# A change to a kernel

A Trainium2 kernel in raw Bass. Each change is traced through the code before it is run; then its result is given, and at the end why.

## The inputs

From the reference program:

~~~python
D_MODEL = 1024
BATCH = 1
SEQ = 1024
DEPTH = 1
EPS = 1e-6
D_CONV = D_MODEL // 2
CONV_K = 3
HEAD_DIM = 64
N_HEADS = (D_MODEL // 2) // HEAD_DIM
N_KV_HEADS = 2
GQA_GROUP = N_HEADS // N_KV_HEADS
D_ATTN = N_HEADS * HEAD_DIM
D_KV = N_KV_HEADS * HEAD_DIM
WINDOW = 128
BLK = 128
D_MIX = D_CONV + D_ATTN
D_IN_PROJ = 3 * D_CONV + D_ATTN + 2 * D_KV
N_EXPERTS = 64
TOP_K = 8
N_GROUPS = 8
TOPK_GROUPS = 4
D_EXPERT = D_MODEL // 4
ROUTED_SCALE = 2.5
MOE_BLK = 128
kernel_name = "hymba_conv_swa_sink_alibi_moe_block"
_drawn_inputs = setup_inputs
def setup_inputs(seed: int = 0) -> dict:
    key = jax.random.key(seed)
    ks = jax.random.split(key, 20)
    f32 = jnp.float32
    nrm = lambda k, shape, scale: jax.random.normal(k, shape, f32) * scale
    gain = lambda k, shape: 1.0 + 0.02 * jax.random.normal(k, shape, f32)
    L = DEPTH
    return {
        "x": jax.random.normal(ks[0], (BATCH, SEQ, D_MODEL), f32),
        "mix_norm_w": gain(ks[1], (L, D_MODEL)),
        "w_in": nrm(ks[2], (L, D_MODEL, D_IN_PROJ), D_MODEL ** -0.5),
        "conv_w": nrm(ks[3], (L, CONV_K, D_CONV), CONV_K ** -0.5),
        "q_norm_w": gain(ks[4], (L, HEAD_DIM)),
        "k_norm_w": gain(ks[5], (L, HEAD_DIM)),
        "sinks": nrm(ks[6], (L, N_HEADS), 0.5),
        "conv_out_norm_w": gain(ks[7], (L, D_CONV)),
        "attn_out_norm_w": gain(ks[8], (L, D_ATTN)),
        "w_out": nrm(ks[9], (L, D_MIX, D_MODEL), D_MIX ** -0.5),
        "ffn_norm_w": gain(ks[10], (L, D_MODEL)),
        "w_router": nrm(ks[11], (L, D_MODEL, N_EXPERTS), D_MODEL ** -0.5),
        "router_bias": nrm(ks[12], (L, N_EXPERTS), 0.01),
        "w_exp_gate": nrm(ks[13], (L, N_EXPERTS, D_MODEL, D_EXPERT), D_MODEL ** -0.5),
        "w_exp_up": nrm(ks[14], (L, N_EXPERTS, D_MODEL, D_EXPERT), D_MODEL ** -0.5),
        "w_exp_down": nrm(ks[15], (L, N_EXPERTS, D_EXPERT, D_MODEL), D_EXPERT ** -0.5),
        "w_sh_gate": nrm(ks[16], (L, D_MODEL, D_EXPERT), D_MODEL ** -0.5),
        "w_sh_up": nrm(ks[17], (L, D_MODEL, D_EXPERT), D_MODEL ** -0.5),
        "w_sh_down": nrm(ks[18], (L, D_EXPERT, D_MODEL), D_EXPERT ** -0.5),
    }
def setup_inputs(seed=0):
    import zlib
    import numpy as np
    out = dict(_drawn_inputs(seed))
    spreads = {}
    factors = {}
    for name, (base, spread) in spreads.items():
        noise = np.random.default_rng([zlib.crc32(name.encode()), seed]).standard_normal(out[name].shape)
        drawn = base * np.exp(spread * noise) if base else spread * noise
        out[name] = __import__('jax').numpy.asarray(drawn.astype(out[name].dtype))
    for name, factor in factors.items():
        out[name] = (out[name] * factor).astype(out[name].dtype)
    return out
~~~

## The kernel

This version passes the check below. Parts that the changes do not touch are left out, as marked.

~~~python
from contextlib import ExitStack
import concourse.bass as bass
from concourse import mybir
F32 = mybir.dt.float32
BF16 = mybir.dt.bfloat16
I32 = mybir.dt.int32
ALU = mybir.AluOpType
ACT = mybir.ActivationFunctionType
AX = mybir.AxisListType
P = 128
EPS = 1e-6
BIG = 1e30
SCALE_ROUTED = 2.5
class Tile:
    def __init__(self, t):
        self.t, self.par, self.buf, self.use = t, t % 2, (t + 1) % 3, t // 3 + 1
        self.rows = slice(t * P, (t + 1) * P)
def hymba_moe(nc, x, mix_norm_w, w_in, conv_w, q_norm_w, k_norm_w, sinks, conv_out_norm_w, attn_out_norm_w,
              w_out, ffn_norm_w, w_router, router_bias, w_exp_gate, w_exp_up, w_exp_down, w_sh_gate, w_sh_up,
              w_sh_down, out):
    S, D = x.shape[1], x.shape[2]
# ... lines 22 to 31 left out
    NG, TOPG, TOPK = 8, 4, 8
    EG = NE // NG
    NT = S // P
    KT = D // P
# ... lines 36 to 38 left out
    JMAX = S * TOPK // P + NE // 2
    JT = JMAX + 6
    MIN_JOBS = S * TOPK // P
    NSLOT = 4
    NSH = NT - 2
# ... lines 44 to 49 left out
    with ExitStack() as ctx:
# ... lines 51 to 61 left out
        psW = ctx.enter_context(nc.psum_tensor("psW", [P, 4, 512], F32))
# ... lines 63 to 143 left out
        jobrow = sb("jobrow", [JMAX, 6])
        jobrow_i = sb("jobrow_i", [JMAX, 2], I32)
# ... lines 146 to 173 left out
        n_jobs = sb("n_jobs", [P, 10], I32)
# ... lines 175 to 198 left out
        s_pv = sem("pv")
        s_proj = sem("proj")
        s_proj_out = sem("proj_out")
        s_logits = sem("logits")
        s_position = sem("position")
        s_outproj = sem("outproj")
        s_qk_norm = sem("qk_norm")
        s_qkT = sem("qkT")
        s_soft = sem("soft")
        s_exps = sem("exps")
        s_pT_ready = sem("pT_ready")
        s_o_norm = sem("o_norm")
        s_yc_sq = sem("yc_sq")
        s_ya_sq = sem("ya_sq")
        s_yc_rms = sem("yc_rms")
        s_ya_rms = sem("ya_rms")
        s_yc_scaled = sem("yc_scaled")
        s_ya_scaled = sem("ya_scaled")
        s_yT_ready = sem("yT_ready")
        s_u_ready = sem("u_ready")
        s_conv = sem("conv")
        s_x1_ready = sem("x1_ready")
        s_x1_sq = sem("x1_sq")
        s_xn_ready = sem("xn_ready")
        s_xnT_ready = sem("xnT_ready")
        s_sigm = sem("sigm")
        s_route = sem("route")
        s_pos_ready = sem("pos_ready")
        s_pre_pe = sem("pre_pe")
        s_post = sem("post")
        s_post_pe = sem("post_pe")
        s_n_jobs = sem("n_jobs_ready")
        s_slots = sem("slots")
        s_jobrow_pe = sem("jobrow_pe")
        s_jobrow = sem("jobrow_ready")
        s_tab_t = sem("tab_t")
        s_tab = sem("tab")
        s_sc_tab = sem("sc_tab")
        s_xg_t = sem("xg_t")
        s_gu = sem("gu")
        s_silu = sem("silu")
        s_h_ready = sem("h_ready")
        s_th = sem("th")
        s_hT_ready = sem("hT_ready")
        s_down = sem("down")
        s_y_ready = sem("y_ready")
        s_xT_ready = sem("xT_ready")
        s_idx_cp = sem("idx_cp")
        s_added = [sem("added_out"), sem("added_x1")]
        s_merged = sem("merged")
        s_zero_st = sem("zero_st")
        s_ab = sem("ab_added")
        s_late = sem("late_ready")
        s_late_st = sem("late_st")
        ab_ld = [sem(f"ab_ld{b}") for b in range(2)]
        s_jobs_ld = sem("jobs_ld")
        s_gu_copy = sem("gu_copy")
        s_dn_copy = sem("dn_copy")
        s_x_sq = sem("x_sq")
        x_ld = [sem(f"x_ld{b}") for b in range(3)]
        g_ld = [sem(f"g_ld{b}") for b in range(2)]
        r_ld = [sem(f"xT_ld{b}") for b in range(NT)]
        sh_st = [sem(f"sh_st{b}") for b in range(2)]
        win_ld = [sem(f"win_ld_{g}") for g in ("c", "h", "b", "q", "kv")]
        gu_ld = [sem(f"gu_ld{b}") for b in range(NSLOT)]
        dn_ld = [sem(f"dn_ld{b}") for b in range(NSLOT)]
        carried = {e.engine: sem(f"carried_{n}") for n, e in
                   (("sp", nc.sync), ("pool", nc.gpsimd), ("dve", nc.vector))}
        N_CONST = 11
        GROUPS = [("c", DC, DC), ("h", 2 * DC, DC), ("b", 0, DC), ("q", 3 * DC, DA), ("kv", 3 * DC + DA, 2 * DKV)]
        NGR = len(GROUPS)
        N_RT = NG + 17
        N_SL = 5
        CD = 13
        tiles = [Tile(t) for t in range(NT)]
        def front(step):
            for T in tiles[:-1]:
                N = tiles[T.t + 1]
                NN = tiles[T.t + 2] if T.t + 2 < NT else None
                step(T, N, NN, tiles[T.t - 1] if T.t else None)
# ... lines 279 to 287 stand in the diff
            two = eng.alloc_register(f"two_{c}")
            eng.reg_load(two, n_jobs[0:1, 6 + c:7 + c])
            with eng.If_ne(two, 0):
                jobs(full * 2, (0, 1))
            one = eng.alloc_register(f"one_{c}")
            eng.reg_load(one, n_jobs[0:1, 8 + c:9 + c])
            with eng.If_ne(one, 0):
                jobs(pairs, (0,))
            return one
        def carry(eng):
            eng.sem_inc(carried[eng.engine], 1)
        def bc(ap, shape):
            return ap.to_broadcast(shape)
        block = ctx.enter_context(nc.Block())
        @block.sync
        def _(sp):
            def load_x(T):
                sp.dma_start(x_sb[:, T.buf], x2[T.rows, :]).then_inc(x_ld[T.buf], 16)
            load_x(tiles[0])
            for g, (_, c0, n) in enumerate(GROUPS):
                sp.dma_start(w_in_sb[:, :, c0:c0 + n], w_in[0].rearrange("(k p) n -> p k n", p=P)[:, :, c0:c0 + n]) \
                  .then_inc(win_ld[g], 16)
                if g == 2:
                    sp.wait_ge(s_const_pool, 15)
            load_x(tiles[1])
            sp.dma_start(w_out_sb, w_out[0].rearrange("(k p) n -> p k n", p=P)).then_inc(s_wout_ld, 16)
            load_x(tiles[2])
            sp.wait_ge(s_const_dve, 5)
            sp.dma_start(table.rearrange("(p q j) c -> p q (j c)", p=P, q=NE * S // (P * P)),
                         bc(tabT[:, 0:P, :].rearrange("p j c -> p (j c)").unsqueeze(1), [P, NE * S // (P * P), 2 * P])) \
              .then_inc(s_init_st, 16)
            sp.dma_start(u_dram[0:2, :], zrow[:, :]).then_inc(s_init_st, 16)
            sp.wait_ge(s_init_st, 32)
            def shift_u(T):
                sp.wait_ge(s_u_ready, T.t + 1)
                sp.dma_start(u_dram[T.t * P + 2:(T.t + 1) * P + 2, :], u_sb).then_inc(s_u_st, 16)
                sp.wait_ge(s_u_st, (T.t + 1) * 16)
                if T.t:
                    sp.wait_ge(s_conv, T.t * 6)
                sp.dma_start(u1, u_dram[T.t * P + 1:(T.t + 1) * P + 1, :]).then_inc(s_u_ld, 16)
                sp.dma_start(u2, u_dram[T.t * P:(T.t + 1) * P, :]).then_inc(s_u_ld, 16)
            def store_xnT(T):
                sp.wait_ge(s_xnT_ready, T.t + 1)
                sp.dma_start(xnT_dram[T.rows, :], xnT.rearrange("p k n -> p (k n)")).then_inc(s_xnT_st, 16)
            shift_u(tiles[0])
            def step(T, N, NN, B):
                if T.t == 1:
                    sp.dma_start(out2[NSH * P:NT * P, :].rearrange("(p q) (h n) -> p (q h) n", p=2, h=2),
                                 bc(zrow[:, :].unsqueeze(1), [2, NLATE * P, DC])) \
                      .then_inc(s_zero_st, 16)
                if B and NN:
                    sp.wait_ge(x1_st[B.par], (B.t // 2 + 1) * 16)
                    sp.wait_ge(s_xn_ready, T.t * 3)
                    load_x(NN)
                if N:
                    shift_u(N)
                if B:
                    store_xnT(B)
            front(step)
            def load_gu(slot, gate, up):
                w = wts[:, slot * SLOTW:slot * SLOTW + 2 * GUW]
                sp.dma_start(w[:, 0:GUW], gate.rearrange("(p k) f -> p (k f)", k=KT)).then_inc(gu_ld[slot], 16)
                sp.dma_start(w[:, GUW:2 * GUW], up.rearrange("(p k) f -> p (k f)", k=KT)).then_inc(gu_ld[slot], 16)
            def load_dn(slot, down):
                w = wts[:, slot * SLOTW + 2 * GUW:(slot + 1) * SLOTW]
                sp.dma_start(w, down.rearrange("(p k) f -> p (k f)", k=FT)).then_inc(dn_ld[slot], 16)
            def load_w(slot, gate, up, down):
                load_gu(slot, gate, up)
                load_dn(slot, down)
            def shared_xT(j):
                buf, ld = shared_place(j)
                sp.dma_start(buf.rearrange("p k n -> p (k n)"), xnT_dram[j * P:(j + 1) * P, :]).then_inc(ld, 16)
            def shared_out(j):
                sp.wait_ge(s_y_ready, j + 1)
                sp.dma_start(out2[j * P:(j + 1) * P, :], ysb[:, j % 2]).then_inc(sh_st[j % 2], 16)
            sp.wait_ge(s_xnT_st, 16 * (NT - 2))
            sp.wait_ge(s_proj, NT * NGR)
            shared_xT(0)
            load_w(0, w_sh_gate[0], w_sh_up[0], w_sh_down[0])
            sp.wait_ge(s_conv, 6 * NT)
# ... lines 368 to 398 left out
            sp.wait_ge(s_n_jobs, 4)
            with sp.Fori(0, (NE - NSLOT) // NSLOT) as i:
                for k in range(NSLOT):
                    e = i * NSLOT + NSLOT + k
                    slot = (k + 1) % NSLOT
                    ended_at = sp.value_load(jend_i[0:1, bass.ds(e - NSLOT, 1)], min_val=0, max_val=JMAX)
# ... lines 405 to 408 left out
            ended_at = sp.value_load(jend_i[0:1, NE - NSLOT:NE - NSLOT + 1], min_val=0, max_val=JMAX)
# ... lines 410 to 413 left out
            n = sp.value_load(n_jobs[0:1, 0:1], min_val=MIN_JOBS, max_val=JMAX)
# ... lines 415 to 425 left out
            sp.wait_ge(s_merged, 8 * NSH)
# ... lines 427 to 429 left out
        def _(pool):
# ... lines 431 to 475 left out
            def store(T):
                pool.wait_ge(s_xn_ready, (T.t + 1) * 3)
                pool.dma_start(xn_dram[T.rows, :], xn).then_inc(s_xn_st, 16)
                pool.dma_start(x1_dram[T.rows, :], x_sb[:, T.buf]).then_inc(x1_st[T.par], 16)
# ... lines 480 to 498 left out
            rsqrt_qk(tiles[0])
            rsqrt_x(tiles[1])
            rsqrt_yc(tiles[0])
            def step(T, N, NN, B):
                if B:
                    rsqrt_xn(B)
                    store(B)
                if T.t >= 2:
                    scatter_slots(T.t - 2)
                rsqrt_ya(T)
                if N:
                    rsqrt_qk(N)
                if NN:
                    rsqrt_x(NN)
                if N:
                    rsqrt_yc(N)
            front(step)
            rsqrt_xn(TB)
            store(TB)
            scatter_slots(NT - 3)
            rsqrt_ya(TL)
            rsqrt_xn(TL)
            store(TL)
            scatter_slots(NT - 2)
            scatter_slots(NT - 1)
            pool.wait_ge(s_sc_tab, 16 * NT * 8)
            pool.wait_ge(s_jobrow, 4)
            for b in range(2):
                pool.indirect_dma_start(out=tabT[0:JMAX, b * HB:(b + 1) * HB, :].rearrange("p j c -> p (j c)"),
                                        out_offset=None, in_=table.rearrange("(r j) c -> r (j c)", j=HB),
                                        in_offset=bass.IndirectOffsetOnAxis(ap=jobrow_i[:, b:b + 1], axis=0),
                                        bounds_check=NE * S // HB - 1, oob_is_err=False).then_inc(s_jobs_ld, 16)
            def gather(j, par, copies):
                if not isinstance(j, int) or j >= NSH + 2:
                    pool.wait_ge(s_xg_t, j - (NSH + 1))
                nc.gpsimd.tensor_copy(gidx[:, par:par + 1], tab_i[:, bass.ds(j - NSH, 1)]).then_inc(s_idx_cp, 1)
                pool.wait_ge(s_idx_cp, copies + 1)
                carry(pool)
                pool.indirect_dma_start(out=xg[:, par], out_offset=None, in_=xn_dram[:, :],
                                        in_offset=bass.IndirectOffsetOnAxis(ap=gidx[:, par:par + 1], axis=0),
                                        bounds_check=S - 1, oob_is_err=False).then_inc(g_ld[par], 16)
            def scatter(j, par, copies):
                nc.gpsimd.tensor_copy(sidx[0][:, par:par + 1], tab_i[0:HB, bass.ds(j - NSH, 1)]).then_inc(s_idx_cp, 1)
                nc.gpsimd.tensor_copy(sidx[1][:, par:par + 1], tabB_i[:, bass.ds(j - NSH, 1)]).then_inc(s_idx_cp, 1)
                pool.wait_ge(s_idx_cp, copies + 2)
                pool.wait_ge(s_y_ready, j + 1)
                for b in range(2):
                    pool.wait_ge(sh_st[b], 8 * NSH)
                for b in range(2):
                    r = slice(b * HB, (b + 1) * HB)
                    pool.wait_ge(s_added[b], (j - NSH) * 16)
                    carry(pool)
                    pool.indirect_dma_start(out=(out2, x1_dram)[b][:, :],
                                            out_offset=bass.IndirectOffsetOnAxis(ap=sidx[b][:, par:par + 1], axis=0),
                                            in_=ysb[r, par], in_offset=None, bounds_check=S - 1,
                                            oob_is_err=False, compute_op=ALU.add).then_inc(s_added[b], 16)
            pool.wait_ge(s_tab, 3)
            pool.wait_ge(x1_st[0], 8 * NT)
            pool.wait_ge(x1_st[1], 8 * NT)
            pool.wait_ge(s_zero_st, 16)
            pool.wait_ge(s_gu, NSH)
            gather(NSH, 0, 0)
            gather(NSH + 1, 1, 1)
            gather(NSH + 2, 0, 2)
            gather(NSH + 3, 1, 3)
            pool.wait_ge(s_n_jobs, 4)
            n = pool.value_load(n_jobs[0:1, 0:1], min_val=MIN_JOBS, max_val=JMAX)
            def jobs(i, ks):
                for k in ks:
                    j = i * 2 + (NSH + k)
                    gather(j + 4, k, i * 6 + (4 + 3 * k))
                    scatter(j, k, i * 6 + (5 + 3 * k))
            routed_jobs(pool, 0, jobs)
            pool.wait_ge(g_ld[0], ((n + 5) // 2) * 16)
            pool.wait_ge(g_ld[1], ((n + 4) // 2) * 16)
            for b in range(2):
                pool.wait_ge(s_added[b], n * 16)
            carry(pool)
            rows = 2 * P
            for a in range(NSH * P // rows):
# ... lines 579 to 585 stand in the diff
                return nc.tensor.matmul(out_, lhsT, rhs, start=start, stop=stop)
            def t_x(T):
                pe.wait_ge(x_ld[T.buf], T.use * 16)
                if T.t == 1:
                    pe.wait_ge(s_uT_ready, 1)
                for k in range(KT):
                    i = nc.tensor.transpose(psT[:, k, :], x_sb[:, T.buf, k * P:(k + 1) * P], ident[:, :])
                i.then_inc(s_tx, 1)
            def project(T, g, ks=range(KT)):
                _, c0, n = GROUPS[g]
                bank = (NGR * T.t + g) % 2
                if 0 in ks:
                    if g == 0:
                        pe.wait_ge(s_uT_ready, T.t + 1)
                    if T.t or g >= 2:
                        pe.wait_ge(s_proj_out, T.t * NGR + (g - 1))
                for k in ks:
                    i = mm(psP[:, bank, 0:n], uT[:, k, :], w_in_sb[:, k, c0:c0 + n], k == 0, k == KT - 1)
                if KT - 1 in ks:
                    i.then_inc(s_proj, 1)
            def t_qk(T):
                pe.wait_ge(s_qk_norm, (T.t + 1) * 8)
                for hp in range(HP):
                    nc.tensor.transpose(psW[:, 0, hp * P:(hp + 1) * P], qn[:, hp * P:(hp + 1) * P], ident[:, :])
                nc.tensor.transpose(psP[:, (NGR * T.t + 4) % 2, 2 * P:3 * P], kn[:, :], ident[:, :]).then_inc(s_tqk, 1)
            def scores(T):
                pe.wait_ge(s_qkT, (T.t + 1) * 2)
                if T.t:
                    pe.wait_ge(s_x1_ready, T.t)
                if T.t >= 2:
                    pe.wait_ge(s_pos_ready, T.t - 1)
                for hp in range(HP):
                    for half in range(0 if T.t else 1, 2):
                        for kv in range(NKV):
                            r = slice(kv * HD, (kv + 1) * HD)
                            h = kv * HP + hp
                            o = psW[:, h // 2, ((h % 2) * 2 + half) * P:((h % 2) * 2 + half + 1) * P]
                            i = mm(o, qT[r, hp, :], kT[r, T.par if half else 1 - T.par, :], True, True)
                i.then_inc(s_scores, 1)
            def t_p(T, first):
                pe.wait_ge(s_exps, (T.t + 1) * 9)
                for h in range(NH):
                    for half in range(1 if first else 0, 2):
                        n = h * 2 + half
                        i = nc.tensor.transpose(psW[:, n // 4, (n % 4) * P:(n % 4 + 1) * P],
                                                s_sb[:, h, half * P:(half + 1) * P], ident[:, :])
                i.then_inc(s_pt, 1)
            def p_v(T, first):
                pe.wait_ge(s_pT_ready, T.t + 1)
                for h in range(NH):
                    v = slice(DKV + (h // HP) * HD, DKV + (h // HP + 1) * HD)
                    o = psW[:, 0, h * HD:(h + 1) * HD]
                    if not first:
                        mm(o, pT[:, 2 * h, :], kv_sb[:, 1 - T.par, v], True, False)
                    i = mm(o, pT[:, 2 * h + 1, :], kv_sb[:, T.par, v], first, True)
                i.then_inc(s_pv, 1)
            def t_y(T):
                pe.wait_ge(s_yc_scaled, T.t + 1)
                pe.wait_ge(s_ya_scaled, T.t + 1)
                if T.t:
                    pe.wait_ge(s_xnT_ready, T.t)
                else:
                    pe.wait_ge(s_uT_ready, 2)
                for k in range(KT):
                    i = nc.tensor.transpose(psT[:, k, :], ys[:, k * P:(k + 1) * P], ident[:, :])
                i.then_inc(s_ty, 1)
            def out_project(T, n):
                if n == 0:
                    pe.wait_ge(s_yT_ready, T.t + 1)
                for k in range(KT):
                    i = mm(psW[:, 2 + n, :], yT[:, k, :], w_out_sb[:, k, n * 512:(n + 1) * 512], k == 0, k == KT - 1)
                if n == 1:
                    i.then_inc(s_outproj, 1)
            def t_xn(T):
                pe.wait_ge(s_xn_ready, (T.t + 1) * 3)
                for k in range(KT):
                    i = nc.tensor.transpose(psT[:, k, :], xn[:, k * P:(k + 1) * P], ident[:, :])
                i.then_inc(s_txn, 1)
            def router(T):
                pe.wait_ge(s_xnT_ready, T.t + 1)
# ... lines 666 to 723 left out
            def gate_up_late(t, ks):
                buf, ld = shared_place(NSH + t)
                if 0 in ks:
                    pe.wait_ge(ld, 16)
                    pe.wait_ge(gu_ld[LATE_SLOT], 32 * LATE_LOADS)
                w = wts[:, LATE_SLOT * SLOTW:LATE_SLOT * SLOTW + 2 * GUW].rearrange("p (m k f) -> p m k f", m=2, k=KT)
                for k in ks:
                    i = mm(psP[:, t, :].rearrange("p (m f) -> p m f", m=2), buf[:, k, :], w[:, :, k, :], k == 0,
                           k == KT - 1)
                if KT - 1 in ks:
                    i.then_inc(s_gu, 1)
# ... lines 735 to 751 left out
            def gate_up(j, ks=range(KT)):
                buf, ld = shared_place(j)
                if 0 in ks:
                    pe.wait_ge(ld, 16)
                    if j >= 2:
                        pe.wait_ge(s_hT_ready, j - 1)
                w = wts[:, 0:2 * GUW].rearrange("p (m k f) -> p m k f", m=2, k=KT)
                for k in ks:
                    i = mm(psP[:, j % 2, :].rearrange("p (m f) -> p m f", m=2), buf[:, k, :], w[:, :, k, :], k == 0,
                           k == KT - 1)
                if KT - 1 in ks:
                    i.then_inc(s_gu, 1)
# ... lines 764 to 772 left out
                           k == 0, k == KT - 1)
                i.then_inc(s_gu, 1)
            def t_h(j, to):
                pe.wait_ge(s_h_ready, j + 1)
                for f in range(FT):
                    i = nc.tensor.transpose(to[:, f * P:(f + 1) * P], hh[:, f * P:(f + 1) * P], ident[:, :])
                i.then_inc(s_th, 1)
            def down(j, ns=(0, 1)):
                if 0 in ns:
                    pe.wait_ge(s_hT_ready, j + 1)
                    pe.wait_ge(dn_ld[0], 16)
                    if j >= 1:
                        pe.wait_ge(s_y_ready, j)
                for n in ns:
                    for f in range(FT):
                        o = 2 * GUW + f * D + n * 512
                        i = mm(psW[:, 2 + n, :], hT[(j + 1) % 2][:, f, :], wts[:, o:o + 512], f == 0, f == FT - 1)
                if 1 in ns:
                    i.then_inc(s_down, 1)
            def down_halves(j, w0):
                pe.wait_ge(s_hT_ready, j + 1)
                pe.wait_ge(s_y_ready, j)
                pe.wait_ge(s_dn_copy, j - (NSH - 2))
                for n in range(2):
                    for f in range(FT):
                        o = f * D + n * 512
                        mm(psW[0:HB, 2 + n, :], hT[0][:, f, 0:HB], wts[:, bass.ds(w0 + (2 * GUW + o), 512)], f == 0,
                           f == FT - 1)
                        i = mm(psW[HB:P, 2 + n, :], hT[0][:, f, HB:P], dn_b[:, o:o + 512], f == 0, f == FT - 1)
                i.then_inc(s_down, 1)
            pe.wait_ge(s_const_pool, 3)
            t_x(tiles[0])
            for g in range(NGR):
                pe.wait_ge(win_ld[g], 16)
                project(tiles[0], g)
            t_x(tiles[1])
            pe.wait_ge(s_const_ld, 16 * N_CONST)
            front(step)
            pe.wait_ge(s_proj_out, NT * NGR)
            pe.wait_ge(gu_ld[0], 32)
            gate_up(0, range(0, 2))
            scores(TL)
            gate_up(0, range(2, KT))
            t_xn(TB)
            gate_up(1, range(0, 6))
            t_p(TL, False)
            gate_up(1, range(6, KT))
            p_v(TL, False)
            t_h(0, psP[:, 0, :])
            router(TB)
            t_h(1, psP[:, 1, :])
            gate_up(2, range(0, 4))
            t_y(TL)
            gate_up(2, range(4, 6))
            out_project(TL, 0)
            position(TB)
            out_project(TL, 1)
            gate_up(2, range(6, KT))
            pe.wait_ge(s_x1_ready, NT)
            down(0)
            gate_up(3, range(0, 2))
            t_xn(TL)
            gate_up(3, range(2, 4))
            router(TL)
            gate_up(3, range(4, KT))
            down(1, (0,))
            t_h(2, psP[:, 0, :])
            position(TL)
            down(1, (1,))
            pe.wait_ge(s_pos_ready, NT)
            mm(psW[0:NE, 1, 0:1], msum[:, NT, :], ones_bf[:, 0:1], True, True).then_inc(s_pre_pe, 1)
            gate_up(4, range(0, 4))
            pe.wait_ge(s_post, 4)
            mm(psW[:, 0, 0:2 * NE], nb_row[:, :], upper_bf[:, :], True, True)
            mm(psW[0:NE, 0, 2 * NE:2 * NE + 1], upper_bf[:, NE:2 * NE], nb2[:, 1:2], True, True) \
                .then_inc(s_post_pe, 1)
            gate_up(4, range(4, KT))
            pe.wait_ge(s_post, 6)
            mm(psW[:, 1, 0:2 * JT], ones_bf[0:NE, :], ended[:, :], True, True)
            mm(psW[0:JMAX, 1, 256:258], ended[:, 0:JMAX], nb2[:, :], True, True)
# ... lines 853 to 859 stand in the diff
            for n, (j0, c) in enumerate(((0, 0), (0, 1), (HB, 0))):
                i = nc.tensor.transpose(psW[:, 1, n * P:(n + 1) * P], tabT[:, j0:j0 + P, c], ident[:, :])
            i.then_inc(s_tab_t, 1)
            t_h(4, psP[:, 0, :])
            down(3)
            t_h(5, psP[:, 1, :])
# ... lines 866 to 873 stand in the diff
                    was = pe.value_load(ring_i[0:1, bass.ds(r, 1)], min_val=0, max_val=NE)
                    now = pe.value_load(ring_i[0:1, bass.ds(r + 1, 1)], min_val=1, max_val=NE)
                    gate_up_halves(r + NSH, k, (now % NSLOT) * SLOTW)
# ... lines 877 to 887 stand in the diff
            down_late(n + NSH, 0)
            t_h_late(n + NSH, 1)
            down_late(n + NSH, 1)
        @block.scalar
        def _(act):
            A = nc.scalar.activation
            def x_square(T):
                act.wait_ge(x_ld[T.buf], T.use * 16)
                A(junk[:, :], x_sb[:, T.buf], ACT.Square, accum_out=st_x[:, 0:1]).then_inc(s_x_sq, 1)
            def read_group(T, g):
                name, _, n = GROUPS[g]
                bank = (NGR * T.t + g) % 2
                dst = {"c": c_sb, "h": h_sb, "b": b_sb, "q": q_sb}.get(name)
                if name == "kv":
                    dst = kv_sb[:, T.par, :]
                if g == 0:
                    act.wait_ge(s_x_rms, (T.t + 1) * 2)
                if T.t:
                    if name == "c":
                        act.wait_ge(s_conv, T.t * 6)
                        act.wait_ge(s_u_st, T.t * 16)
                    if name == "h":
                        act.wait_ge(s_u_ready, T.t)
                    if name == "b":
                        act.wait_ge(s_conv, T.t * 6)
                    if name in "qkv":
                        act.wait_ge(s_qk_norm, T.t * 8)
                    if name == "kv":
                        act.wait_ge(s_pv, T.t)
                act.wait_ge(s_proj, T.t * NGR + g + 1)
                A(dst, psP[:, bank, 0:n], ACT.Copy, scale=st_x[:, 2:3]).then_inc(s_proj_out, 1)
            def read_qk(T):
                act.wait_ge(s_tqk, T.t + 1)
                if T.t:
                    act.wait_ge(s_scores, T.t)
                A(qT.rearrange("p h n -> p (h n)"), psW[:, 0, :], ACT.Copy, scale=qw[:, 0:1]).then_inc(s_qkT, 1)
                A(kT[:, T.par, :], psP[:, (NGR * T.t + 4) % 2, 2 * P:3 * P], ACT.Copy, scale=kw[:, 0:1]).then_inc(s_qkT, 1)
            def exps(T, first):
                a = P if first else 0
                act.wait_ge(s_soft, (T.t + 1) * 5)
                for h in range(NH):
                    A(s_sb[:, h, a:2 * P], s_sb[:, h, a:2 * P], ACT.Exp, bias=st_s[:, 2, h:h + 1],
                      accum_out=st_s[:, 4, h:h + 1]).then_inc(s_exps, 1)
                A(st_s[:, 5, :], st_s[:, 3, :], ACT.Exp).then_inc(s_exps, 1)
            def read_p(T, first):
                act.wait_ge(s_pt, T.t + 1)
                if first:
                    act.wait_ge(s_init_st, 32)
                    act.wait_ge(s_const_dve, CD + 3 + NH)
                    A(pT[:, :, :].rearrange("p (h a) k -> p h a k", a=2)[:, :, 1, :],
                      psW[:, :, :].rearrange("p b (a c k) -> p (b a) c k", a=2, c=2)[:, :, 1, :], ACT.Copy) \
                        .then_inc(s_pT_ready, 1)
                else:
                    act.wait_ge(s_pv, T.t)
                    A(pT.rearrange("p h k -> p (h k)"), psW[:, :, :].rearrange("p b n -> p (b n)"), ACT.Copy) \
                        .then_inc(s_pT_ready, 1)
            def y_conv_square(T):
                act.wait_ge(s_conv, (T.t + 1) * 6)
                A(junk[:, 0:DC], y_conv, ACT.Square, accum_out=st_y[:, 0, 0:1]).then_inc(s_yc_sq, 1)
            def y_conv_scale(T):
                act.wait_ge(s_yc_rms, (T.t + 1) * 2)
                A(y_conv, y_conv, ACT.Copy, scale=st_y[:, 2, 0:1]).then_inc(s_yc_scaled, 1)
            def y_attn_square(T):
                act.wait_ge(s_o_norm, (T.t + 1) * 3)
                A(junk[:, DC:2 * DC], y_attn, ACT.Square, accum_out=st_y[:, 0, 1:2]).then_inc(s_ya_sq, 1)
            def y_attn_scale(T):
                act.wait_ge(s_ya_rms, (T.t + 1) * 2)
                A(y_attn, y_attn, ACT.Copy, scale=st_y[:, 2, 1:2]).then_inc(s_ya_scaled, 1)
            def x1_square(T):
                act.wait_ge(s_x1_ready, T.t + 1)
                A(junk[:, :], x_sb[:, T.buf], ACT.Square, accum_out=st_n[:, 0:1]).then_inc(s_x1_sq, 1)
            def read_xn(T):
                act.wait_ge(s_txn, T.t + 1)
                act.wait_ge(s_outproj, T.t + 1)
                A(xnT, psT[:, :, :], ACT.Copy).then_inc(s_xnT_ready, 1)
            def sigmoid(T):
                act.wait_ge(s_logits, T.t + 1)
                act.wait_ge(s_yT_ready, T.t + 1)
                A(sc[:, :], psW[:, 1, 0:NE], ACT.Sigmoid).then_inc(s_sigm, 1)
            def step(T, N, NN, B):
# ... lines 968 to 1047 left out
            act.wait_ge(s_n_jobs, 4)
            n_less_2 = act.value_load(n_jobs[0:1, 1:2], min_val=MIN_JOBS - 2, max_val=JMAX - 2)
# ... lines 1050 to 1054 left out
            def jobs(i, ks):
# ... lines 1056 to 1060 left out
            one = routed_jobs(act, 1, jobs)
# ... lines 1062 to 1071 left out
        def _(dve):
# ... lines 1073 to 1342 left out
            def copy_gu(r, par):
                e = dve.value_load(ringB_i[0:1, bass.ds(r, 1)], min_val=1, max_val=NE)
# ... lines 1345 to 1348 left out
            def copy_dn(r):
                e = dve.value_load(ringB_i[0:1, bass.ds(r, 1)], min_val=1, max_val=NE)
                dve.wait_ge(s_down, r + NSH)
                loaded(dn_ld, e, 16)
                V.tensor_copy(dn_b, wts[:, bass.ds((e % NSLOT) * SLOTW + 2 * GUW, FT * D)]).then_inc(s_dn_copy, 1)
# ... lines 1354 to 1368 left out
            read_shared(0, 0)
            route(TL)
            read_pos(TL)
            slots(TL)
            dve.wait_ge(s_pre_pe, 1)
            V.tensor_scalar(cnt_i[:, 0:1], psW[0:NE, 1, 0:1], 1.0, float(HB - 1), ALU.max, ALU.add).then_inc(s_post, 1)
            dve.wait_ge(s_post, 1)
            V.tensor_scalar(cnt_i[:, 1:2], cnt_i[:, 0:1], 6, None, ALU.arith_shift_right).then_inc(s_post, 1)
            dve.wait_ge(s_post, 2)
            V.tensor_copy(nb2[:, 1:2], cnt_i[:, 1:2]).then_inc(s_post, 1)
            dve.wait_ge(s_post, 3)
            V.tensor_copy(nb_row[:, :], bc(nb2[:, 1:2], [NE, P])).then_inc(s_post, 1)
            dve.wait_ge(s_txn, NT)
            dve.wait_ge(x1_st[0], 8 * NT)
            dve.wait_ge(x1_st[1], 8 * NT)
            dve.wait_ge(s_post_pe, 1)
            V.tensor_copy(jend_col[:, :], psW[0:NE, 0, 2 * NE:2 * NE + 1]).then_inc(s_post, 1)
            dve.wait_ge(s_post, 5)
            V.tensor_scalar(ended[:, :], iota_j[:, :], jend_col[:, 0:1], None, ALU.is_ge).then_inc(s_post, 1)
            V.tensor_copy(base, psW[:, 0, 0:2 * NE]).then_inc(s_post, 1)
            h_mul(3, 1, one_col[:, 0:1])
            read_shared(1, 1)
            V.memset(ring_i[:, 0:1], 0).then_inc(s_post, 1)
            dve.wait_ge(s_post, 8)
            V.tensor_scalar(jend_f[:, :], base[:, NE:2 * NE], 1.0, None, ALU.add).then_inc(s_post, 1)
            dve.wait_ge(s_post, 9)
            V.tensor_scalar(jend_i[:, :], jend_f[:, :], 1, None, ALU.arith_shift_right).then_inc(s_post_pe, 1)
            dve.wait_ge(s_post_pe, 3)
            V.tensor_copy(jobrow[:, 0:4], psW[0:JMAX, 1, 256:260]).then_inc(s_jobrow_pe, 1)
            dve.wait_ge(s_jobrow_pe, 1)
            for b in range(2):
                V.scalar_tensor_tensor(out=jobrow[:, 4 + b:5 + b], in0=jobrow[:, 2 * b:2 * b + 1],
                                       scalar=float(S // HB), in1=iota_p[0:JMAX, b:b + 1], op0=ALU.mult,
                                       op1=ALU.add).then_inc(s_jobrow, 1)
            dve.wait_ge(s_jobrow, 2)
            for b in range(2):
                V.tensor_tensor(jobrow_i[:, b:b + 1], jobrow[:, 4 + b:5 + b], jobrow[:, 2 * b + 1:2 * b + 2],
                                ALU.subtract).then_inc(s_jobrow, 1)
            V.tensor_scalar(ring_i[:, 1:JT + 1], psW[:, 1, 0:JT], 1.0, float(NE), ALU.add, ALU.min) \
             .then_inc(s_post_pe, 1)
            V.tensor_scalar(ringB_i[:, :], psW[:, 1, JT:2 * JT], 1.0, float(NE), ALU.add, ALU.min) \
             .then_inc(s_post_pe, 1)
            dve.wait_ge(s_post_pe, 4)
            V.tensor_scalar(n_jobs[:, 0:1], jend_i[:, NE - 1:NE], 0.0, None, ALU.add).then_inc(s_post_pe, 1)
            dve.wait_ge(s_post_pe, 6)
            V.tensor_scalar(n_jobs[:, 1:2], n_jobs[:, 0:1], -2.0, None, ALU.add).then_inc(s_post, 1)
            dve.wait_ge(s_post, 10)
            V.tensor_scalar(n_jobs[:, 2:4], n_jobs[:, 0:2], 1, None, ALU.arith_shift_right).then_inc(s_n_jobs, 1)
            V.tensor_scalar(n_jobs[:, 4:6], n_jobs[:, 0:2], 2, None, ALU.arith_shift_right).then_inc(s_n_jobs, 1)
            dve.wait_ge(s_n_jobs, 2)
            V.scalar_tensor_tensor(out=n_jobs[:, 6:8], in0=n_jobs[:, 4:6], scalar=-2.0, in1=n_jobs[:, 2:4],
                                   op0=ALU.mult, op1=ALU.add).then_inc(s_n_jobs, 1)
            V.scalar_tensor_tensor(out=n_jobs[:, 8:10], in0=n_jobs[:, 2:4], scalar=-2.0, in1=n_jobs[:, 0:2],
                                   op0=ALU.mult, op1=ALU.add).then_inc(s_n_jobs, 1)
            dve.wait_ge(s_post_pe, 5)
            h_mul(4, 0, one_col[:, 0:1])
            read_shared(2, 0)
            dve.wait_ge(dn_ld[0], 16)
            V.tensor_copy(dn_b, wts[:, 2 * GUW:2 * GUW + FT * D]).then_inc(s_dn_copy, 1)
            dve.wait_ge(s_gu, 3)
            dve.wait_ge(s_xnT_st, 16 * NT)
            copy_gu(0, 0)
            h_mul(5, 1, one_col[:, 0:1])
            read_tab()
            read_shared(3, 1)
            read_shared(4, 0)
            read_xT(NSH, 0)
            read_xT(NSH + 1, 1)
            dve.wait_ge(s_xn_st, 16 * NT)
            copy_gu(1, 1)
            h_mul(NSH, 0, tab_w[:, 0:1])
            read_shared(NSH - 1, (NSH - 1) % 2)
            read_xT(NSH + 2, 0)
            copy_dn(0)
            copy_gu(2, 0)
            h_mul(NSH + 1, 1, tab_w[:, 1:2])
            read_xT(NSH + 3, 1)
            copy_dn(1)
            copy_gu(3, 1)
            def jobs(i, ks):
# ... lines 1449 to 1456 stand in the diff
            for t in range(NLATE):
                h_mul(less_2 + (NSH + 2 + t), t, one_col[:, 0:1])
            for t in range(NLATE):
                dve.wait_ge(ab_ld[t], 32)
                V.tensor_tensor(ab[:, t, 0], ab[:, t, 0], ab[:, t, 1], ALU.add).then_inc(s_ab, 1)
                dve.wait_ge(s_ab, t + 1)
                dve.wait_ge(s_down, less_2 + (NSH + 3 + t))
                V.tensor_tensor(ab[:, t, 1], psW[:, 2:4, :].rearrange("p a n -> p (a n)"), ab[:, t, 0], ALU.add) \
                 .then_inc(s_late, 1)
_INS = ["x", "mix_norm_w", "w_in", "conv_w", "q_norm_w", "k_norm_w", "sinks", "conv_out_norm_w", "attn_out_norm_w",
        "w_out", "ffn_norm_w", "w_router", "router_bias", "w_exp_gate", "w_exp_up", "w_exp_down", "w_sh_gate",
        "w_sh_up", "w_sh_down"]
def kernel(**inputs):
    import numpy as _np
    import concourse.bacc as _bacc
    from concourse import mybir as _mybir
    from concourse.bass_utils import run_bass_kernel_spmd as _run
    nc = _bacc.Bacc("TRN2", target_bir_lowering=False, num_devices=1)
    arrays, args = {}, []
    for name in _INS:
        a = _np.ascontiguousarray(inputs[name])
        arrays[f"in_{name}_dram"] = a
        args.append(nc.dram_tensor(f"in_{name}_dram", a.shape, _mybir.dt.from_np(a.dtype), kind="ExternalInput").ap())
    shape = inputs["x"].shape
    args.append(nc.dram_tensor("out_0_dram", shape, _mybir.dt.from_np(_np.dtype("float32")),
                               kind="ExternalOutput").ap())
    hymba_moe(nc, *args)
    r = _run(nc, [arrays], core_ids=[0])
    return r.results[0]["out_0_dram"]
~~~

## The check

Each version is built for the chip and then run in the instruction-level simulator with its race detector on. The run must end, and the outputs must be finite and agree with the reference within bounds. A version can fail by a data race, a semaphore race, a deadlock, NaN or inf, wrong values, a read of memory that it has not written, or a refusal by the build. The simulator fills memory that was never written with NaN and refuses most reads of bytes that still belong to an earlier tile.

## Change 1, to the kernel above

~~~diff
--- before.py
+++ after.py
@@ -279,9 +279,11 @@
         TB, TL = tiles[-2:]
         def shared_place(j):
             return xT_shared[j], r_ld[j]
-        def routed_jobs(eng, c, jobs):
-            pairs = eng.value_load(n_jobs[0:1, 2 + c:3 + c], min_val=MIN_JOBS // 2 - c, max_val=JMAX // 2)
-            full = eng.value_load(n_jobs[0:1, 4 + c:5 + c], min_val=MIN_JOBS // 4 - c, max_val=JMAX // 4)
+        def pair_counts(eng, c):
+            return (eng.value_load(n_jobs[0:1, 2 + c:3 + c], min_val=MIN_JOBS // 2 - c, max_val=JMAX // 2),
+                    eng.value_load(n_jobs[0:1, 4 + c:5 + c], min_val=MIN_JOBS // 4 - c, max_val=JMAX // 4))
+        def routed_jobs(eng, c, jobs, counts=None):
+            pairs, full = counts or pair_counts(eng, c)
             with eng.Fori(0, full) as i:
                 jobs(i * 2, (0, 1))
                 jobs(i * 2 + 1, (0, 1))
@@ -579,7 +581,6 @@
                 pool.dma_start(out2[a * rows:(a + 1) * rows, :].rearrange("(p r) n -> p (r n)", r=2),
                                x1_dram[a * rows:(a + 1) * rows, :].rearrange("(p r) n -> p (r n)", r=2),
                                accum_op=ALU.add, max_dma_last_dim=8192).then_inc(s_merged, 16)
-            pool.wait_ge(s_merged, 16 * NSH * P // rows)
         @block.tensor
         def _(pe):
             def mm(out_, lhsT, rhs, start, stop):
@@ -853,7 +854,11 @@
             mm(psW[0:JMAX, 1, 258:260], ended[:, JT:JT + JMAX], nb2[:, :], True, True).then_inc(s_post_pe, 1)
             t_h(3, psP[:, 1, :])
             down(2)
-            gate_up(5)
+            gate_up(5, range(0, 3))
+            pe.wait_ge(s_n_jobs, 4)
+            gate_up(5, range(3, 5))
+            counts = pair_counts(pe, 0)
+            gate_up(5, range(5, KT))
             pe.wait_ge(s_jobs_ld, 32)
             pe.wait_ge(s_post_pe, 6)
             pe.wait_ge(s_jobrow, 4)
@@ -866,8 +871,6 @@
             down(4)
             t_job(NSH, 0, 1)
             t_job(NSH + 1, 1, 1)
-            pe.wait_ge(s_n_jobs, 4)
-            n = pe.value_load(n_jobs[0:1, 0:1], min_val=MIN_JOBS, max_val=JMAX)
             def jobs(i, ks):
                 for k in ks:
                     r = i * 2 + k
@@ -877,11 +880,12 @@
                     down_halves(r + NSH - 1, (was % NSLOT) * SLOTW)
                     t_job(r + NSH + 2, k, i + 2)
                     t_h(r + NSH, psW[:, 0, :])
-            routed_jobs(pe, 0, jobs)
+            routed_jobs(pe, 0, jobs, counts)
+            n = pe.value_load(n_jobs[0:1, 0:1], min_val=MIN_JOBS, max_val=JMAX)
             last = pe.value_load(ring_i[0:1, bass.ds(n, 1)], min_val=0, max_val=NE)
-            gate_up_late(0, range(0, 2))
+            gate_up_late(0, range(0, 4))
             down_halves(n + (NSH - 1), (last % NSLOT) * SLOTW)
-            gate_up_late(0, range(2, KT))
+            gate_up_late(0, range(4, KT))
             gate_up_late(1, range(0, 2))
             t_h_late(n + NSH, 0)
             gate_up_late(1, range(2, KT))
@@ -1449,8 +1453,8 @@
                 for k in ks:
                     r = i * 2 + (2 + k)
                     h_mul(r + NSH, k, tab_w[:, bass.ds(r, 1)])
+                    copy_dn(r)
                     read_xT(r + (NSH + 2), k)
-                    copy_dn(r)
                     copy_gu(r + 2, k)
             routed_jobs(dve, 1, jobs)
             less_2 = dve.value_load(n_jobs[0:1, 1:2], min_val=MIN_JOBS - 2, max_val=JMAX - 2)
~~~

### Trace

1. The hunks in order:
   - Hunk 1: `pair_counts` takes over the two `value_load`s. `routed_jobs` gains `counts=None` and uses `counts or pair_counts(eng, c)`.
   - Hunk 2: Pool loses its last `wait_ge(s_merged, ...)`, which followed the accumulating DMAs into `out2`.
   - Hunk 3: PE splits `gate_up(5)` (psP bank 1) into 0..2, 3..4 and 5..7. `wait_ge(s_n_jobs, 4)` and `pair_counts(pe, 0)` move between the pieces.
   - Hunk 4: PE's old `s_n_jobs` wait and load of `n` go from before `def jobs`.
   - Hunk 5: PE passes `counts` and loads `n` after the loop. `gate_up_late(0)` (psP bank 0) is split 0..3 and 4..7 around `down_halves`.
   - Hunk 6: in the DVE loop, `copy_dn(r)` moves ahead of `read_xT(r + (NSH + 2), k)`. This touches dn_b, wts, `s_dn_copy` and `s_down`.

2. Hunk 1. A two-element tuple is truthy, so PE does not load the counts again. ACT and DVE pass nothing and load `pairs` then `full` in the old order. For c=0 the columns are 2 and 4; for c=1 they are 3 and 5. Bounds: S=1024 and TOPK=8 give MIN_JOBS 64 and JMAX 96, so `pairs` lies in 32..48 and `full` in 16..24, as before. Closed.

3. Hunk 2. NT=8 and NSH=6, so the loop runs over 768/256 = 3 DMAs. Each adds 16, giving 48. The removed wait was for 16*6*128//256 = 48. Does anything else hold the kernel open until these land? SP has `sp.wait_ge(s_merged, 8 * NSH)`, which is 48, the full count. The Trainium skill's DMA page says that only the full increment means all data has landed. With three DMAs sharing the semaphore an intermediate value would be ambiguous, but 48 is the total. The only printed increments of `s_merged` are these three. Pool issues nothing printed after them that reads out2. Closed by SP's wait.

4. Hunk 3, deadlock. Can PE wait for `s_n_jobs` 4 while DVE still needs something PE has yet to issue? The increments come from four DVE instructions. DVE's path to them is as follows.
   - `h_mul(3, 1, ...)`: PE's `t_h(3, ...)` already waits on `s_h_ready` 4, ahead of gate_up(5), so this is past.
   - `read_shared(1, 1)`: needs down(1). `down(2)` waits `s_y_ready` 2 ahead of gate_up(5).
   - `dve.wait_ge(s_post_pe, 3)`: the three increments are PE's `psW[0:NE, 0, ...]` matmul, DVE's jend_i, and PE's `psW[0:JMAX, 1, 258:260]` matmul. The last is issued before `t_h(3)`.
   - After that: `s_jobrow_pe` 1, `s_jobrow` 2, `s_post_pe` 4, `s_post_pe` 6, `s_post` 10 and `s_n_jobs` 2. DVE's own work meets all of them: ring_i makes 4, ringB_i 5 and n_jobs[0] 6. `s_post` has 4 before, then jend_col 5, ended 6, base 7, ring memset 8, jend_f 9 and n_jobs[1] 10.
   
   `h_mul(4, ...)`, `read_shared(2, 0)` and DVE's wait on `s_gu` 3 all come after the fourth `s_n_jobs` increment. No edge returns to gate_up(5) pieces 3..7. Closed.

5. Hunk 3, data. `pair_counts(pe, 0)` reads n_jobs columns 2 and 4. They are written by the `n_jobs[:, 2:4]` and `n_jobs[:, 4:6]` instructions, the first two increments of `s_n_jobs`, and the wait is for 4. No printed instruction writes n_jobs after the fourth. The wait stands before pieces 3..4 and the loads after them, all in PE program order. Closed.

6. Hunk 3, accumulation. gate_up(5) starts at `k == 0` in the first piece and stops at k=7 in the last. `0 in ks` is true only for 0..2, so `s_hT_ready` 4 and the xT load are waited on once. `KT - 1 in ks` is true only for 5..7, so `s_gu` rises once. No matmul stands between the pieces, so no other start flag can clear the bits of psP bank 1. The previous user of that bank, `t_h(3, psP[:, 1, :])`, has been read once `s_hT_ready` is 4. Closed.

7. Hunk 4, names. Is `n` used between its old and new positions on PE? `for n, (j0, c) in enumerate(...)` rebinds it to a Python int, and stays at 2 afterwards. The `jobs` body uses r, k, i, was and now only. `routed_jobs` is given `counts`. The next use is `bass.ds(n, 1)` for `last`, after the new load. t_job's body is left out, but its printed calls pass all indices as arguments. Closed by the new `n = pe.value_load(...)` line.

8. Does PE's loop lose an ordering by dropping the later wait? The earlier `s_n_jobs` wait is on the same engine and still precedes everything that followed the old one. ring_i, read by `was` and `now`, is covered by `pe.wait_ge(s_post_pe, 6)`, which is untouched. The load of `n` after the loop reads n_jobs[0], which DVE's wait on `s_post_pe` 6 places before the counts are written. Closed.

9. Hunk 5. `gate_up_late(0, range(0, 4))` has the same first-piece waits (`ld` 16 and `gu_ld[LATE_SLOT]`) at the same place. Only k=2 and k=3 move ahead of `down_halves(n + 5, ...)`. They write psP bank 0, which k=0 had already begun there, while `down_halves` writes psW banks 2 and 3. The start flag of `down_halves` therefore cannot clear bits in psP. The second piece holds k=7, so `s_gu` is incremented after `down_halves` as before. The operands are the late slot and the shared xT buffer, both covered by the k=0 waits. Closed.

10. Hunk 6, deadlock. Let DVE be in trip r. The new order is h_mul(r+6), copy_dn(r), read_xT(r+8), copy_gu(r+2). `copy_dn(r)` waits `s_down` ≥ r+6, which is the completion of down index r+5. PE's trip r issues gate_up_halves(r+6), down_halves(r+5), t_job(r+8), t_h(r+6). So copy_dn waits for an earlier PE point than read_xT, whose data comes from t_job(r+8).
    - First trip, r=2: copy_dn(2) needs `s_down` 8 from down_halves(7). That waits `s_dn_copy` ≥ 7-4 = 3, given by the initial copy, copy_dn(0) and copy_dn(1), all before the loop.
    - Middle, r=30: down_halves(35) needs `s_dn_copy` 31. The initial copy plus copy_dn(0..29) makes 31.
    - Last, r=n-1: down_halves(n+4) needs n, and copies up to n-2 give n. After the loop, down_halves(n+5) needs n+1, given by copy_dn(n-1).
    
    None of these needs read_xT(r+8).

11. Could the wait for expert weights in copy_dn close a cycle through SP? `loaded(dn_ld, e, 16)` is for job r's B expert. Its slot's former owner is e-4. Each expert has at least one half block (`ALU.max` with 1.0), so at least three half blocks separate the two, and e-4's last job is r-1 or earlier. SP's exact waits are left out. The reuse of the slot can require work only up to job r-1, that is down index r+5 and copy_dn(r-1), both reachable without read_xT(r+8), which serves job r+2. No cycle is shown.

12. Hunk 6, races. copy_dn writes dn_b; its last reader is down_halves(r+5). `dve.wait_ge(s_down, r + NSH)` inside copy_dn covers it, and the PE page states that matmuls complete in order. The wait never rested on read_xT. In the other direction, an `s_dn_copy` count used to imply that read_xT(r+8) was done. Its printed consumer, `down_halves`, reads hT, wts and dn_b, none of which read_xT supplies. SP reusing a slot can only find copy_dn earlier than before. read_xT and copy_gu keep their mutual order. Closed as far as printed lines go; the bodies of read_xT and gate_up_halves are left out.

13. Weighing. No step found a fault. The riskiest new access is PE's early count load inside gate_up(5), closed by `pe.wait_ge(s_n_jobs, 4)` and by DVE's chain needing nothing beyond `s_post_pe` 3 from PE. Next is the earlier copy_dn, closed by its own `s_down` wait. The removed Pool wait is duplicated on SP. The forecast is that the version passes.

Verdict before the run: it passes the check (chance of passing: 91 in 100).

### Result

The version passed the check.

## Why change 1 passed

A near version failed with a data race:

~~~text
PsumBankConflict: PSUM bank conflict (core 0): Activation READ(psW) and the earlier PE WRITE(psW) both use PSUM bank 6, partitions 0-31, and nothing orders them: the earlier instruction is PE instruction #3924 and engine Activation is only synchronized with PE instructions through #3909.
Prior Instruction I-3805 :  PE Matmult out=[dt.float32@psW_set+1024:[[2048, 64], [1, 512]]] in=[dt.float32@wts_set:R[PE_tmp_3803][[26624, 128], [1, 512]], dt.float32@area_set+13312:[[14336, 128], [1, 64]]] start_tensor_calc=True stop_tensor_calc=False tile_size=(128, 64) tile_position=(0, 0) 
[cut]
~~~

From that version to this one:

~~~diff
--- before.py
+++ after.py
@@ -857,5 +857,4 @@
             gate_up(5, range(0, 3))
             pe.wait_ge(s_n_jobs, 4)
-            n = pe.value_load(n_jobs[0:1, 0:1], min_val=MIN_JOBS, max_val=JMAX)
             gate_up(5, range(3, 5))
             counts = pair_counts(pe, 0)
@@ -883,4 +882,5 @@
                     t_h(r + NSH, psW[:, 0, :])
             routed_jobs(pe, 0, jobs, counts)
+            n = pe.value_load(n_jobs[0:1, 0:1], min_val=MIN_JOBS, max_val=JMAX)
             last = pe.value_load(ring_i[0:1, bass.ds(n, 1)], min_val=0, max_val=NE)
             gate_up_late(0, range(0, 4))
~~~

The easiest place to break was the Python name `n` on PE. `for n, (j0, c) in enumerate(((0, 0), (0, 1), (HB, 0)))` stands after `gate_up(5, ...)` and leaves `n` equal to 2.

The near version loaded `n` between the first two `gate_up(5)` pieces, so the job count was lost before its first use. By the code, the tail then became `down_halves(2 + 5, ...)`, waiting for `s_hT_ready` 8, `s_y_ready` 7 and `s_dn_copy` 3. The real count is at least 64, so `s_y_ready` should be at least 69. Those waits are long met, and PE writes psW over results not yet read.

The message fits: a PE matmul on 64 partitions at `psW_set+1024`, with a register offset into `wts_set`, as in `psW[0:HB, 2 + n, :]`, and an Activation read of the same bank that nothing orders. That this is the tail call is likely, since the message does not name the call.

Here `n = pe.value_load(n_jobs[0:1, 0:1], ...)` follows both the enumerate loop and `routed_jobs`, so `last`, `down_halves` and `down_late` get the true count. The original kernel was protected by loading `n` after that loop too. `counts` may be loaded early because nothing printed rebinds it. The deciding rule is Python name binding, read from the code.

On a chip. No chip run of this version is shown, and a pass in the simulator leaves that open.

The trace in hindsight. The forecast was right. Step 7 decided it: it found that the `for` loop "rebinds it to a Python int, and stays at 2 afterwards", and closed on the load that follows. Step 13 ranked the early count load and `copy_dn` as riskiest, not this name. One detail in step 2 is false: the ranges 32..48 and 16..24 hold for c=0 only, since with c=1 the printed lower bounds are 31 and 15; the change leaves them as they were, so the step's conclusion stands. Steps 11 and 12 rested partly on left-out lines: SP's slot waits, and the bodies of `read_xT` and `gate_up_halves`. The pass settles for the simulator that the earlier `copy_dn` and the removed `s_merged` wait neither hang nor race there.

To carry over. When a register load is moved earlier in a kernel builder's Python, check every rebinding of its name between the new load and each use, loop variables included. A small integer left in the name turns later semaphore waits into ones already met.
